# A change to a kernel

A Trainium2 kernel in raw Bass. Each change is traced through the code before it is run; then its result is given, and at the end why.

## The inputs

From the reference program:

~~~python
D_MODEL = 1024
BATCH = 1
SEQ = 1024
DEPTH = 2
DEC_BATCH = 8
DEC_SEQ = 4
PAST_LEN = 2048
PAGE_SIZE = 128
D_MIX = D_MODEL
H_A = 4
W_A = (3 * D_MIX) // 8
DV_A = W_A // H_A
DK_A = DV_A // 2
CHUNK_A = 128
POOL_WINDOWS = (2, 4, 8, 16)
G_B = 4
W_B = D_MIX // 4
CG_B = W_B // G_B
POOL_HIST = 15
DH_C = 64
W_C = D_MIX - W_A - W_B
H_C = W_C // DH_C
Q_BLOCK = 128
D_FF = 4 * D_MODEL
EPS = 1e-6
FGATE_BIAS_C = 3.0
IN_SIZES = (H_A * DK_A, H_A * DK_A, W_A, H_A, H_A, W_A, W_B, W_C, W_C, W_C, H_C)
N_IN = H_A * DK_A * 2 + W_A * 2 + H_A * 2 + W_B + W_C * 3 + H_C
kernel_name = "hymba_mlstm_pool_fox_decode_step"
_drawn_inputs = setup_inputs
def setup_inputs(seed: int = 0) -> dict:
    key = jax.random.key(seed)
    ks = jax.random.split(key, 26)
    f32 = jnp.float32
    def nrm(k, shape, s):
        return jax.random.normal(k, shape, f32) * s
    n_pages = PAST_LEN // PAGE_SIZE
    n_phys = (5 * DEC_BATCH * n_pages + 3) // 4
    page_table = jax.random.permutation(ks[0], n_phys)[:DEC_BATCH * n_pages].reshape(DEC_BATCH, n_pages).astype(jnp.int32)
    off_fa = col_offset(4)
    off_fc = col_offset(10)
    gate_off = jnp.zeros((N_IN,), f32)
    gate_off = gate_off.at[off_fa:off_fa + H_A].set(jnp.linspace(3.0, 6.0, H_A))
    gate_off = gate_off.at[off_fc:off_fc + H_C].set(FGATE_BIAS_C)
    return {
        "x_prompt": nrm(ks[1], (BATCH, SEQ, D_MODEL), 1.0),
        "x_sample": nrm(ks[2], (DEC_BATCH, DEC_SEQ, D_MODEL), 1.0),
        "c_prompt": nrm(ks[3], (BATCH, D_MODEL), 1.0),
        "c_sample": nrm(ks[4], (DEC_BATCH, D_MODEL), 1.0),
        "cache_k": nrm(ks[5], (DEPTH, n_phys, PAGE_SIZE, H_C, DH_C), 1.0),
        "cache_v": nrm(ks[6], (DEPTH, n_phys, PAGE_SIZE, H_C, DH_C), 1.0),
        "cache_logf": jax.nn.log_sigmoid(nrm(ks[7], (DEPTH, n_phys, PAGE_SIZE, H_C), 1.0) + FGATE_BIAS_C),
        "page_table": page_table,
        "state_C": nrm(ks[8], (DEPTH, DEC_BATCH, H_A, DV_A, DK_A), 0.1),
        "state_n": nrm(ks[9], (DEPTH, DEC_BATCH, H_A, DK_A), 0.1),
        "state_m": nrm(ks[10], (DEPTH, DEC_BATCH, H_A), 0.5),
        "state_pool": nrm(ks[11], (DEPTH, DEC_BATCH, POOL_HIST, W_B), 1.0),
        "w_ada": nrm(ks[12], (DEPTH, D_MODEL, 6 * D_MODEL), 0.5 * D_MODEL ** -0.5),
        "b_ada": nrm(ks[13], (DEPTH, 6 * D_MODEL), 0.02),
        "g_norm1": 1.0 + nrm(ks[14], (DEPTH, D_MODEL), 0.05),
        "g_norm2": 1.0 + nrm(ks[15], (DEPTH, D_MODEL), 0.05),
        "w_in": nrm(ks[16], (DEPTH, D_MODEL, N_IN), D_MODEL ** -0.5),
        "b_in": nrm(ks[17], (DEPTH, N_IN), 0.02) + gate_off[None, :],
        "g_head_a": 1.0 + nrm(ks[18], (DEPTH, H_A, DV_A), 0.05),
        "w_pool": nrm(ks[19], (DEPTH, G_B, CG_B, CG_B), CG_B ** -0.5),
        "s_pool": 1.0 + nrm(ks[20], (DEPTH, W_B), 0.1),
        "w_out": nrm(ks[21], (DEPTH, D_MIX, D_MODEL), D_MIX ** -0.5),
        "w_up": nrm(ks[22], (DEPTH, D_MODEL, D_FF), D_MODEL ** -0.5),
        "w_down": nrm(ks[23], (DEPTH, D_FF, D_MODEL), D_FF ** -0.5),
        "g_final": 1.0 + nrm(ks[24], (D_MODEL,), 0.05),
    }
def setup_inputs(seed=0):
    import zlib
    import numpy as np
    out = dict(_drawn_inputs(seed))
    spreads = {}
    factors = {'cache_logf': 4.945, 'g_head_a': 8.0, 's_pool': 3.16}
    for name, (base, spread) in spreads.items():
        noise = np.random.default_rng([zlib.crc32(name.encode()), seed]).standard_normal(out[name].shape)
        drawn = base * np.exp(spread * noise) if base else spread * noise
        out[name] = __import__('jax').numpy.asarray(drawn.astype(out[name].dtype))
    for name, factor in factors.items():
        out[name] = (out[name] * factor).astype(out[name].dtype)
    return out
~~~

## The kernel

This version passes the check below. Parts that the changes do not touch are left out, as marked.

~~~python
import numpy as np
import concourse.bass as bass
from concourse import mybir
from concourse.alu_op_type import AluOpType as ALU
F32, F32R, I32, BF16 = mybir.dt.float32, mybir.dt.float32r, mybir.dt.int32, mybir.dt.bfloat16
ACT = mybir.ActivationFunctionType
AXX = mybir.AxisListType.X
P = 128
LAYERS, DM, DFF = 2, 1024, 4096
SEQ, NB, NT = 1024, 8, 4
NS = NB * NT
TOK = SEQ + NS
NCH, CW = 3, TOK // 3
KT = DM // P
# ... lines 15 to 24 left out
QA, KA, VA, GT, OA, U, QC, KC, VC, NF = 0, 2, 4, 7, 8, 11, 13, 16, 19, 22
# ... lines 26 to 38 left out
def trunk(nc, xT, cT, consts, suffix, params, g_final, w_first, first_params, w_ada, next_params, w_in, w_out, w_ff, state, hist, kv, lfT, pages,
# ... lines 40 to 51 left out
    ROW = TOK * 4
# ... lines 53 to 67 left out
    F = tile("F", [P, NF, TOK], F0)
# ... lines 69 to 71 left out
    raw = [tile(f"raw{s}", [P, KT, P], W0 + 4096 * s) for s in range(2)]
    whi = [tile(f"whi{s}", [P, KT, P], W0 + 4096 * (2 + s), F32R) for s in range(2)]
    wlo = [tile(f"wlo{s}", [P, KT, P], W0 + 4096 * (4 + s), F32R) for s in range(2)]
# ... lines 75 to 86 left out
    def sem(name):
        if name not in named:
            named[name] = nc.alloc_semaphore(name)
            sems.append(named[name])
        return named[name]
# ... lines 92 to 110 left out
    sq_last = [tile(f"square_last{s}", [P, TOK], F0 + (13 + s) * ROW) for s in range(2)]
    ss = tile("squares", [P, TOK], F0 + 12 * ROW)
# ... lines 113 to 119 left out
    SUMS = ("squared", "added")
    ROOTS = ("summed", "rooted", "inverted", "spread")
    HALVES = ("chain", "few", "scaled", "modded", "high", "low")
    def norm(name, parts):
        return {n: sem(f"{name}_{n}") for n in parts}
    def square(act, N, j, total, parts):
        if j >= 3:
            act.wait_ge(N["added"], j - 2)
        nc.scalar.activation(total[:] if j == 0 else parts[j % 2][:], x[:, j, :], ACT.Square).then_inc(N["squared"], 1)
    def add_square(dve, N, j, total, parts):
        if j == 0 or j == KT - 1:
            return
        dve.wait_ge(N["squared"], j + 1)
        if j >= 2:
            dve.wait_ge(N["added"], j - 1)
        nc.vector.tensor_tensor(total[:], total[:], parts[j % 2][:], ALU.add).then_inc(N["added"], 1)
    i_norm = norm("start", SUMS)
    i_in, i_x, i_con, i_cond, i_sig, i_cs = (sem(f"start_{n}") for n in ("loaded", "rows_in", "constants", "conditions", "sigmoid", "silu"))
    i_seg, i_scan, i_off, i_sum, i_out, i_suf = (sem(f"start_{n}") for n in ("segments", "scanned", "offsets", "sums", "sums_out", "suffix"))
    i_g = [sem(f"start_gathered{l}") for l in range(LAYERS)]
    a_loaded = [sem(f"start_ada{s}") for s in range(4)]
    a_done, a_taken, a_folded, a_moved, a_padded = (sem(f"start_ada_{n}") for n in ("done", "taken", "folded", "moved", "padded"))
    pages_n = lfT.shape[0] // LAYERS
    HP = HC * PG
    Glf = [tile(f"Glf{l}", [P, HC, PG], aH0 + 4 * HP * l) for l in range(LAYERS)]
    seg = tile("seg", [P, HC, PG], aH0 + 4 * HP * LAYERS)
    suf = tile("suf", [P, P], aH0 + 4 * HP * (LAYERS + 1))
# ... lines 147 to 160 left out
    def spread_roots(pe, N):
        pe.wait_ge(N["inverted"], 1)
        for half in range(2):
            for g in (half, 2 + half):
                r = slice(32 * g, 32 * g + 32)
                last = nc.tensor.matmul(PS[:, 6 + g // 2, NQ * half:NQ * (half + 1)], con[r, CONST["head"]][:, 0:P], rr[r, 0:NQ],
                                        start=True, stop=True, skip_group_check=True)
            if half == 0:
# ... lines 169 to 171 left out
            pe.wait_ge(N["spread"], half + 1)
# ... lines 173 to 183 left out
    def scale_rows(dve, N, sc, sh):
        link = chain_on(dve, N["chain"])
        def lower_half(k):
            dve.wait_ge(N["high"], k + 1)
            nc.vector.tensor_tensor(aL[:, k, 0:SEQ], plain[k % 4][:], aH[:, k, 0:SEQ].bitcast(F32), ALU.subtract).then_inc(N["low"], 1)
        def sample_columns():
# ... lines 190 to 195 left out
            link(nc.vector.tensor_copy(aH[:, :, SEQ:TOK], few[:]))
            nc.vector.tensor_tensor(aL[:, :, SEQ:TOK], few[:], aH[:, :, SEQ:TOK].bitcast(F32), ALU.subtract).then_inc(N["few"], 1)
        for k in range(KT):
# ... lines 199 to 205 stand in the diff
        lower_half(KT - 2)
        lower_half(KT - 1)
    def stream(name, source, spot=lambda n: n % 2, home=lambda n: (whi[n % 2], wlo[n % 2]), freed=lambda n: NCH * (n - 1) if n >= 2 else 0, landed_before=0):
        loaded = [sem(f"{name}_loaded{i}") for i in range(2)]
        s = {n: sem(f"{name}_{n}") for n in ("high", "split", "done", "room", "used")}
        def landed(n):
            return 16 * sum(spot(i) == spot(n) for i in range(landed_before, n + 1))
        def load(sp, n):
# ... lines 214 to 216 left out
            sp.dma_start(raw[spot(n)][:], source(n).rearrange("a p k n -> (a p) k n")).then_inc(loaded[spot(n)], 16)
        def split_high(pool, n):
            pool.wait_ge(loaded[spot(n)], landed(n))
            if freed(n):
                pool.wait_ge(s["done"], freed(n))
            nc.gpsimd.tensor_copy(home(n)[0][:], raw[spot(n)][:]).then_inc(s["high"], 1)
        def split_low(dve, n):
            wh, wl = home(n)
            dve.wait_ge(s["high"], n + 1)
            nc.vector.tensor_tensor(wl[:], raw[spot(n)][:], wh[:].bitcast(F32), ALU.subtract).then_inc(s["split"], 1)
        return s, load, split_high, split_low
    def part_product(p, part, k, high, low, home=None):
        wh, wl = home or (whi[p], wlo[p])
# ... lines 230 to 235 left out
        for part in range(NCH):
# ... lines 237 to 284 left out
    BLOCKS = 2 * KT // 2
    first = len(sems)
    i_norm.update(norm("norm1", ROOTS))
# ... lines 288 to 294 stand in the diff
        def _(sp):
# ... lines 296 to 301 stand in the diff
                for q in range(4):
                    sp.dma_start(past_sums[l, 8 * q:8 * q + HC].rearrange("h b (n s) -> (b n) h s", s=PG), Glf[l][q::4]).then_inc(i_out, 16)
            sp.dma_start(cs[:], cT).then_inc(i_cond, 16)
            with nc.allow_non_contiguous_dma(reason="one page a partition"):
                sp.dma_start(pcol[:], pages.rearrange("a n -> n a")).then_inc(i_cond, 16)
            ada(0)
# ... lines 308 to 318 stand in the diff
                for q in range(4):
# ... lines 320 to 328 stand in the diff
                sums_out(l)
            sp.dma_start(gfin[:], g_final).then_inc(i_in, 16)
# ... lines 331 to 334 left out
        def _(pool):
# ... lines 336 to 338 left out
            for l in range(LAYERS):
                pool.indirect_dma_start(out=Glf[l][:].rearrange("p h n -> p (h n)"), out_offset=None, in_=lfT,
                                        in_offset=bass.IndirectOffsetOnAxis(ap=pcol[:], axis=0),
# ... lines 342 to 345 left out
        def _(act):
            act.wait_ge(i_cond, 32)
            nc.scalar.activation(sig[:], cs[:].rearrange("p a b -> p (a b)"), ACT.Sigmoid).then_inc(i_sig, 1)
            for i in range(BLOCKS):
                act.wait_ge(a_done, i + 1)
                if i >= 2:
                    act.wait_ge(a_folded, i - 1)
# ... lines 353 to 362 stand in the diff
                pe.wait_ge(a_loaded[i % 4], 16 * (i // 4) + 16)
                if i >= 2:
# ... lines 365 to 380 left out
            def offsets(l):
                if l == 0:
                    pe.wait_ge(i_suf, 16)
                pe.wait_ge(i_scan, l + 1)
                nc.tensor.matmul(PS[:, 4, 8 * l:8 * l + HC], suf[:], Glf[l][:, :, PG - 1], start=True, stop=True).then_inc(i_off, 1)
            pe.wait_ge(a_padded, 2)
            for i in range(BLOCKS):
# ... lines 388 to 394 left out
                if i == SUMMED_AT:
                    pe.wait_ge(i_norm["added"], KT - 2)
                    pe.wait_ge(i_norm["squared"], KT)
                    sum_squares(pe, i_norm, ss, sq_last[(KT - 1) % 2])
                if i == SPREAD_AT:
                    spread_roots(pe, i_norm)
            fold(BLOCKS - 1)
        @block.vector
        def _(dve):
# ... lines 404 to 418 left out
            for i in range(BLOCKS):
# ... lines 420 to 424 left out
                if i in OFFSETS_AT:
                    l = OFFSETS_AT[i]
# ... lines 427 to 441 stand in the diff
            dve.wait_ge(a_padded, 3)
            dve.wait_ge(i_w["split"], 2)
# ... lines 444 to 460 left out
    def phase_norm(S, N, first, dest, sc, sh):
# ... lines 462 to 474 left out
        def spread(pe, ph):
            w = WIDE[ph] // 4
            pe.wait_ge(N["inverted"], first + ph + 1)
            for half in range(2):
# ... lines 479 to 483 left out
                pe.wait_ge(N["spread"], 2 * (first + ph) + half + 1)
# ... lines 485 to 502 left out
        def low(dve, ph, k):
            dve.wait_ge(N["high"], KT * (first + ph) + k + 1)
            r = prompt(ph)
            nc.vector.scalar_tensor_tensor(dl[:, k, r], buffer(ph, k)[:, 0:tokens(ph)], mod[:, sh + k, 0:1], dh[:, k, r].bitcast(F32),
                                           ALU.add, ALU.subtract).then_inc(N["low"], 1)
        def samples(dve, link):
# ... lines 509 to 516 left out
            nc.vector.tensor_tensor(dl[:, :, SEQ:TOK], few_[:], dh[:, :, SEQ:TOK].bitcast(F32), ALU.subtract).then_inc(N["few"], 1)
# ... lines 518 to 528 left out
    NPAN = len(ORDER)
# ... lines 530 to 561 left out
    def projection(l):
        begun = l > 0
        s, load, split_high, split_low = stream("in", lambda n: w_in[l * NPAN + n:l * NPAN + n + 1], spot=lambda n: n % 2 if n < 6 else 0,
# ... lines 565 to 567 left out
        biased, spilled, gated, zeroed, par_loaded = (sem(f"in_{n}") for n in ("biased", "spilled", "gated", "zeroed", "parameters"))
        logs_done, rows_done, exped, turned_rows, cols_done = (sem(f"rows_{n}") for n in ("logs", "ready", "exp", "turned", "columns"))
        row_store, pool_load, pool_store, late_load, late_store = (sem(f"in_{n}") for n in ("rows_out", "history", "pool_out", "state", "late_out"))
        averaged, pooled, mixed_pool, tails = (sem(f"pool_{n}") for n in ("averaged", "product", "moved", "tails"))
        names = ("query", "scores", "maxima", "clipped", "exp", "masked", "weighted", "out", "decay", "scaled", "values", "valued",
                 "keys", "update", "state", "moved", "squares", "rooted", "normal", "heads", "joined")
        S = {n: sem(f"unit_{n}") for n in names}
        chain = sem("in_chain")
        cached, cacheable = sem("in_values_moved"), sem("in_values_turned")
# ... lines 577 to 580 left out
        ada_loaded = [sem(f"ada_loaded{i}") for i in range(3)]
        ada_rows, ada_taken, ada_folded, ada_moved, ada_clean = (sem(f"ada_{n}") for n in ("rows", "taken", "folded", "moved", "clean"))
# ... lines 583 to 596 left out
        with nc.Block() as block:
            @block.sync
            def _(sp):
                if begun:
                    sp.dma_start(par[:], params[bass.ds(l, 1)].rearrange("a p n -> (a p) n")).then_inc(par_loaded, 16)
                sp.dma_start(x_spill, x[:]).then_inc(spilled, 16)
                with nc.allow_non_contiguous_dma(reason="rows of 15"):
                    for j in range(2):
                        sp.dma_start(ext[:, j, :, 0:HIST], hist[bass.ds(l, 1), :, j].rearrange("a p b n -> (a p) b n")).then_inc(pool_load, 16)
# ... lines 606 to 609 left out
                for n in range(2, NPAN):
# ... lines 611 to 613 left out
                    for g in loads_at.get(n, ()):
                        for i in groups[g][1]:
                            load_ada(i)
                    if n == 8:
                        sp.wait_ge(rows_done, 2)
                        sp.dma_start(o_lf[bass.ds(l, 1)].rearrange("a p n -> (a p) n"), LC[0:HC, :]).then_inc(row_store, 16)
                        sp.dma_start(o_m[bass.ds(l, 1)].rearrange("a p n -> (a p) n"), mtrow[0:HA, SEQ - 1:SEQ]).then_inc(row_store, 16)
                        with nc.allow_non_contiguous_dma(reason="32 values"):
                            sp.dma_start(o_ms[bass.ds(l, 1)].rearrange("a p n -> (a p) n"), sam(mtrow)[:, :, NT - 1]).then_inc(row_store, 16)
                        sp.wait_ge(tails, 1)
                        sp.dma_start(o_pool[bass.ds(l, 1)].rearrange("a p b n -> (a p) b n"), tail[:]).then_inc(pool_store, 16)
                        for j in range(2):
                            sp.dma_start(o_pools[bass.ds(l, 1), :, j].rearrange("a p b n -> (a p) b n"), ext[:, j, :, NT:NT + HIST]).then_inc(pool_store, 16)
                sp.wait_ge(S["query"], CH + 1)
                sp.wait_ge(S["scaled"], CH + 1)
                sp.dma_start(C0[:], state[bass.ds(l, 1)].rearrange("a p b n -> (a p) b n")).then_inc(late_load, 16)
                sp.wait_ge(S["state"], CH)
                for e in range(2):
                    sp.dma_start(o_C[bass.ds(l, 1), 64 * e:64 * e + 64].rearrange("a p b n -> (a p) b n"),
                                 CT[64 * e:64 * e + 64].rearrange("p (b e) n -> p b e n", e=2)[:, :, e]).then_inc(late_store, 16)
                sp.wait_ge(s["room"], NCH * 18)
                sp.dma_start(o_k[bass.ds(l, 1)].rearrange("a p b n -> (a p) b n"), F[:, KC:KC + 3, :]).then_inc(late_store, 16)
# ... lines 636 to 643 stand in the diff
                    ch, n = UNITS[u]
                    pool.wait_ge(S["exp"], u + 1)
                    v_ = E[u % 2][0:n, :].rearrange("p (h t) -> p h t", h=HA)[:, :, 0:n]
# ... lines 647 to 655 left out
                split_high(pool, 2)
# ... lines 657 to 659 left out
                nc.gpsimd.tensor_copy(F[32:32 + HA, GT, :], F[96:96 + HA, QA, :]).then_inc(gated, 1)
                pool.wait_ge(gated, 1)
                nc.gpsimd.tensor_copy(F[0:HA, GT, :], F[32:32 + HA, QA, :]).then_inc(gated, 1)
                pool.wait_ge(gated, 2)
                pool.wait_ge(s["room"], 2 * NCH)
                nc.gpsimd.tensor_copy(F[64:64 + HC, GT, :], F[32:32 + HC, QA + 1, :]).then_inc(gated, 1)
                pool.wait_ge(gated, 3)
                for n in range(3, START):
                    split_high(pool, n)
# ... lines 669 to 675 left out
                split_high(pool, START)
                for n in range(START, NPAN):
                    if n + 1 < NPAN:
                        split_high(pool, n + 1)
# ... lines 680 to 872 left out
            def _(act):
# ... lines 874 to 884 left out
                def pool_moved(j):
                    act.wait_ge(pooled, j + 1)
                    nc.scalar.activation(three(F[:, U + j, :]), PS[:, 3:6, 0:CW], ACT.Identity, scale=par[:, PARAM["pool"]][:, j:j + 1]).then_inc(mixed_pool, 1)
# ... lines 888 to 943 left out
                for n in range(2, NPAN):
# ... lines 945 to 949 left out
                    if n == 14:
                        act.wait_ge(row_store, 48)
# ... lines 952 to 992 left out
            def _(dve):
# ... lines 994 to 1008 left out
                def maxima():
# ... lines 1010 to 1022 left out
                    nc.vector.tensor_tensor(w[:, SEQ:TOK].rearrange("p (b t) -> p b t", b=NB), sam(R3), end(sam(Mrow), NB, NT),
                                            ALU.subtract).then_inc(rows_done, 1)
# ... lines 1025 to 1027 left out
                    nc.vector.tensor_tensor(sam(arow), per_token(m0), sam(Mrow), ALU.subtract).then_inc(rows_done, 1)
# ... lines 1029 to 1033 left out
                def averages(j):
                    if j == 0:
# ... lines 1036 to 1039 left out
                        nc.vector.tensor_copy(tail[:], F[:, U:U + 2, SEQ - HIST:SEQ]).then_inc(tails, 1)
# ... lines 1041 to 1240 left out
    KVp = [tile(f"KVp{i}", [P, 2 * HC * DH], a) for i, a in enumerate(kv0)]
# ... lines 1242 to 1265 left out
    NU = len(units)
    chunks = lambda u: units[u][1] // 4 + 1
    LAST = 3 * NB - 1
    assert LAST + 2 == NU + 1
    slots = []
    def slot_table():
        def take(key, owner):
            slots.append((key, owner))
        for i in range(NU + 2):
            if i < NU and i % CH == 0:
# ... lines 1276 to 1286 stand in the diff
            if i >= 2:
                take(("mixed", i - 2), "act")
            if i == 0:
# ... lines 1290 to 1297 stand in the diff
    index = {key: i for i, (key, _) in enumerate(slots)}
    emptied = [sum(o == owner for _, o in slots[:i + 1]) for i, (_, owner) in enumerate(slots)]
    bank = {key: 4 + i % 4 for i, (key, _) in enumerate(slots)}
    piece = {}
    for u in range(NU):
        for e in range(2):
            for a in range(chunks(u)):
                piece[u, e, a] = len(piece)
    piece_user = [u for u, e, a in piece]
    def attention(l):
# ... lines 1308 to 1313 stand in the diff
        def is_full(eng, key):
            eng.wait_ge(S["filled"], index[key] + 1)
        def is_empty(eng, key):
# ... lines 1317 to 1321 left out
        with nc.Block() as block:
            @block.sync
            def _(sp):
                def sums_of(b):
                    rows = past_sums[bass.ds(l, 1), :, b].rearrange("a r (o n) -> (a r) o n", o=1).to_broadcast([32, NT, PAST // 4])
# ... lines 1327 to 1329 left out
                for i in range(NB * STEPS):
                    b, step = divmod(i, STEPS)
                    if step == 0 and b >= 3:
                        is_full(sp, ("past turned", b - 3))
                        sums_of(b)
                    if i >= RING:
                        sp.wait_ge(S["past_mixed"], i - RING + 1)
                    for q in range(GP):
                        n = b * PAGES + step * GP + q
                        page = sp.value_load(ptab[0:1, n:n + 1], min_val=0, max_val=kv.shape[1] - 1)
                        sp.dma_start(KVp[GP * (i % RING) + q][:], kv[bass.ds(l, 1), bass.ds(page, 1)].rearrange("a c p n -> (a c p) n"))\
# ... lines 1341 to 1347 stand in the diff
                nc.gpsimd.tensor_copy(future[:], c("tri")).then_inc(S["masks"], 1)
                nc.gpsimd.memset(Qb[:], 0.0).then_inc(S["zero"], 1)
# ... lines 1350 to 1353 left out
                for j in range(3):
                    for e in range(2):
                        r = hp(e)
                        h = 2 * j + e
                        nc.gpsimd.tensor_copy(Qb[r, :, j, h * NT:(h + 1) * NT], F[r, QC + j, SEQ:TOK].rearrange("p (b t) -> p b t", b=NB))\
# ... lines 1359 to 1366 left out
                for i in range(NU):
# ... lines 1368 to 1372 left out
                    b, part = divmod(i, 3)
# ... lines 1374 to 1376 left out
                    if part == 0:
                        pool.wait_ge(S["past_exp"], b + 1)
# ... lines 1379 to 1384 stand in the diff
                    for half in range(2):
                        for e in range(2):
                            key = ("forget", j, e, half)
                            has_room(pe, key)
                            nc.tensor.matmul(PS[:, bank[key], :], con[0:HC, CONST["head"]][:, (2 * j + e) * P:(2 * j + e + 1) * P],
                                             F[0:HC, GT, half * 512:(half + 1) * 512], start=True, stop=True).then_inc(S["filled"], 1)
                def query_key(i):
# ... lines 1392 to 1395 left out
                    for half in range(qb // 4 + 1):
                        m = min(512, n - 512 * half)
                        for e in range(2):
                            nc.tensor.matmul(PS[:, 2 * e + half, 0:m], F[hp(e), QC + j, qb * P:(qb + 1) * P],
                                             F[hp(e), KC + j, 512 * half:512 * half + m], start=True, stop=half < qb // 4)
# ... lines 1401 to 1404 left out
                def turn(u):
                    for e in range(2):
                        pe.wait_ge(S["scaled"], 2 * u + e + 1)
                        for a in range(chunks(u)):
                            key = ("turned", u, e, a)
# ... lines 1410 to 1413 left out
                def mixed(u):
                    j, qb = units[u]
                    key = ("mixed", u)
# ... lines 1417 to 1459 left out
                def past_mixed(b):
                    key = ("past mixed", b)
                    has_room(pe, key)
                    is_empty(pe, ("past turned", b))
                    for step in range(STEPS):
                        i = b * STEPS + step
                        for q in range(GP):
                            last = nc.tensor.matmul(PS[32 * q:32 * q + 32, bank[key], 0:HC * DH], PTs[b % 2][:, step, 32 * q:32 * q + 32],
                                                    KVp[GP * (i % RING) + q][:, HC * DH:2 * HC * DH], start=step == 0,
                                                    stop=step == STEPS - 1 and q < GP - 1, skip_group_check=True)
                        last.then_inc(S["past_mixed"], 1)
                    is_empty(pe, ("new turned", b))
                    nc.tensor.matmul(PS[96:128, bank[key], 0:HC * DH], PTn[b % 2][:, 96:128], vC[0:NS, CH, :], start=False, stop=True,
                                     skip_group_check=True).then_inc(S["filled"], 1)
# ... lines 1474 to 1494 left out
                for i in range(NU + 2):
                    if i < NU:
# ... lines 1497 to 1505 stand in the diff
                        mixed(i - 2)
                    if i == 0:
# ... lines 1508 to 1515 stand in the diff
                        turn_weights()
                    if i == LAST + 2:
                        pick()
            def turned_copy(eng, copy, name, u):
                for e in range(2):
                    for a in range(chunks(u)):
                        key = ("turned", u, e, a)
                        if slots[index[key]][1] == name:
                            is_full(eng, key)
                            at_ = piece[u, e, a]
                            if at_ >= 6:
                                is_full(eng, ("mixed", piece_user[at_ - 6]))
                            m = min(4, units[u][1] + 1 - 4 * a)
                            copy(PT[at_ % 6][:, 0:m, :], PS[:, bank[key], 0:m * P].rearrange("p (k n) -> p k n", k=m)).then_inc(S[name], 1)
            @block.vector
            def _(dve):
                link = chain_on(dve, S["chain"])
                def forget(j):
# ... lines 1534 to 1539 stand in the diff
                def lows(i):
                    j, qb = units[i]
                    n = (qb + 1) * P
                    for e in range(2):
# ... lines 1544 to 1546 left out
                        if i >= 2:
                            is_full(dve, ("turned", i - 2, e, chunks(i - 2) - 1))
# ... lines 1549 to 1552 left out
                def new():
                    key = ("new",)
                    is_full(dve, key)
# ... lines 1556 to 1561 left out
                def scores(b):
                    key = ("scores", b)
                    is_full(dve, key)
# ... lines 1565 to 1570 left out
                def past_mixed(b):
                    key = ("past mixed", b)
                    is_full(dve, key)
                    if b:
                        dve.wait_ge(S["selected"], b)
                    mask = c("own").rearrange("p (h o) -> p h o", o=1).to_broadcast([P, HC, DH])
                    nc.vector.tensor_tensor(picked[:], PS[:, bank[key], 0:HC * DH].rearrange("p (h d) -> p h d", h=HC), mask, ALU.mult)\
                        .then_inc(S["dve"], 1)
                    is_empty(dve, key)
                    nc.vector.tensor_reduce(OsB[:, b, :], picked[:].rearrange("p h d -> p d h"), axis=AXX, op=ALU.add).then_inc(S["selected"], 1)
                def gather_stats():
                    key = ("stats",)
                    is_full(dve, key)
# ... lines 1584 to 1586 left out
                    nc.vector.tensor_tensor(four(share[:]), wide_top, four(both[:, 0, :]), ALU.subtract).then_inc(S["gap"], 1)
# ... lines 1588 to 1592 left out
                def pick_weights():
                    key = ("weights",)
                    is_full(dve, key)
# ... lines 1596 to 1600 left out
                def picked_out():
                    key = ("picked",)
                    is_full(dve, key)
                    link(nc.vector.tensor_copy(F[:, QC:QC + 3, SEQ:TOK].rearrange("p j (b t) -> p j b t", b=NB),
                                               PS[:, bank[key], 0:12 * NB].rearrange("p (b j t) -> p j b t", b=NB, j=3)))
                four = lambda a: a.rearrange("p (q r) -> p q r", q=4)
                wide_top = top[:].rearrange("p (o r) -> p o r", o=1).to_broadcast([NB, 4, 32])
                for i in range(NU + 2):
                    if i < NU:
# ... lines 1610 to 1632 stand in the diff
                copy = lambda out, in_: nc.scalar.activation(out, in_, ACT.Copy)
                def forget(j):
# ... lines 1635 to 1640 stand in the diff
                def exps(i):
                    n = (units[i][1] + 1) * P
                    for e in range(2):
# ... lines 1644 to 1646 left out
                def mixed(u):
                    j, qb = units[u]
                    key = ("mixed", u)
                    is_full(act, key)
                    copy(F[:, QC + j, qb * P:(qb + 1) * P], PS[:, bank[key], 0:P]).then_inc(S["act"], 1)
# ... lines 1652 to 1656 left out
                def past_turned(b):
                    key = ("past turned", b)
                    is_full(act, key)
                    if b >= 2:
                        is_full(act, ("past mixed", b - 2))
                    copy(PTs[b % 2][:], PS[:, bank[key], :].rearrange("p (k n) -> p k n", k=GP)).then_inc(S["act"], 1)
                    key = ("new turned", b)
                    is_full(act, key)
                    copy(PTn[b % 2][:], PS[0:NS, bank[key], 0:P]).then_inc(S["act"], 1)
                for i in range(NU + 2):
                    if i < NU:
# ... lines 1668 to 1670 left out
                    if 1 <= i <= NU:
                        turned_copy(act, copy, "act", i - 1)
                    b, part = divmod(i, 3)
# ... lines 1674 to 1682 left out
    def out_and_mlp(l):
# ... lines 1684 to 1710 left out
        s, load, split_high, split_low = stream("ff", lambda n: w_out[l * KT + n:l * KT + n + 1] if n < KT else
# ... lines 1712 to 1715 left out
        reload, high, late_high, mixed, chain, residual, stored = (sem(f"out_{n}") for n in
# ... lines 1717 to 1721 left out
        ada_single = sem("ada_loaded_single")
        ada_rows, ada_taken, ada_folded, ada_moved, ada_clean, nxt_loaded = (sem(f"ada_{n}") for n in ("rows", "taken", "folded", "moved", "clean", "next"))
# ... lines 1724 to 1729 left out
        with nc.Block() as block:
# ... lines 1731 to 1754 left out
                            sp.dma_start(y[:, k, COLS[ph]], out_rows[:, k, COLS[ph]]).then_inc(stored, 16)
                    sp.wait_ge(stored, 32 * KT)
            @block.gpsimd
# ... lines 1758 to 1765 stand in the diff
                    split_high(pool, part + 1)
                for n in range(4, KT):
                    split_high(pool, n)
                for n in range(KT, AHEAD):
                    split_high(pool, n)
            @block.tensor
            def _(pe):
# ... lines 1773 to 1786 left out
                def third(n, part, operands, tile_ready=None, half=None):
                    for k in range(KT):
# ... lines 1789 to 1791 left out
                        if half and k == 4:
                            half()
# ... lines 1794 to 1832 left out
                by_phases(0, (hH, hL), lambda part, k: pe.wait_ge(mixed, KT * part + k + 1))
# ... lines 1834 to 1862 left out
            def _(act):
# ... lines 1864 to 1905 left out
                for k in range(KT):
                    nc.scalar.activation(hH[:, k, cut(0)], F[:, MIX[k], cut(0)], ACT.Copy).then_inc(high, 1)
# ... lines 1908 to 1927 left out
            def _(dve):
# ... lines 1929 to 1941 left out
                def mix_low(part, k):
# ... lines 1943 to 1946 left out
                    nc.vector.tensor_tensor(hL[:, k, cut(part)], F[:, MIX[k], cut(part)], hH[:, k, cut(part)].bitcast(F32), ALU.subtract).then_inc(mixed, 1)
# ... lines 1948 to 1963 left out
                def add_part(run, ph, j):
# ... lines 1965 to 1972 left out
                    nc.vector.tensor_tensor(t, t, S[f"square{j % 2}"][:, 0:WIDE[ph]], ALU.add).then_inc(N["added"], 1)
# ... lines 1974 to 1980 left out
                def by_phases(run):
# ... lines 1982 to 1984 left out
                    for ph in range(2):
                        for j in range(KT):
                            beside = tiles_beside.get(j, ()) if ph else ()
                            if ph and j == 1:
                                invert(dve, 0)
                            if ph and not final:
                                for k in tiles_beside.get(j - 1, ()):
# ... lines 1992 to 1997 left out
                            if ph == 0:
# ... lines 1999 to 2001 left out
                                if j + 2 < KT:
                                    split_low(dve, START_OF[run] + j + 2)
                            if ph and j in (1, 2) and not final:
                                split_low(dve, START_OF[run] + KT + j - 1)
                    if not final:
# ... lines 2007 to 2014 stand in the diff
                dve.sem_inc(s["used"], KT)
                mid[3](dve, 1)
                mid[7](dve, link)
                for g in range(FF_GROUPS):
                    for j in range(KT):
# ... lines 2020 to 2022 left out
                        if n == KT:
                            split_low(dve, n + 2)
# ... lines 2025 to 2027 left out
                        nc.vector.tensor_tensor(aL[:, j, :], t, aH[:, j, :].bitcast(F32), ALU.subtract).then_inc(s["used"], 1)
                        if n > KT:
                            split_low(dve, n + 2)
                    if g < last_group:
                        for j in range(KT):
# ... lines 2033 to 2037 left out
                            split_low(dve, n + 2)
# ... lines 2039 to 2187 left out
~~~

## The check

Each version is built for the chip and then run in the instruction-level simulator with its race detector on. The run must end, and the outputs must be finite and agree with the reference within bounds. A version can fail by a data race, a semaphore race, a deadlock, NaN or inf, wrong values, a read of memory that it has not written, or a refusal by the build. The simulator fills memory that was never written with NaN and refuses most reads of bytes that still belong to an earlier tile. The race detector takes semaphore waits and drains, with what follows from them, as order. Queue order serves between TensorE's matmuls and transposes, except in the row-tile case below; on another engine it does not order a compute instruction's write after an earlier compute instruction's read, whatever the distance. It also counts as data races, when nothing orders them, two engines on one PSUM bank and 32-partition quadrant, reads included; two matmuls from different row tiles of one tiling mode into one bank and quadrant; and two Pool instructions in which different Q7 cores both read or both write the same 16 partitions, the cores being counted from each operand's start partition. A wait on an engine's compute instruction covers its earlier compute instructions. Most reads of SBUF or PSUM bytes last written under another tensor's name are refused, padding included.

## Change 1, to the kernel above

~~~diff
--- before.py
+++ after.py
@@ -199,7 +199,7 @@
             if k >= 4:
                 dve.wait_ge(N["low"], k - 3)
             nc.vector.tensor_tensor(two(plain[k % 4][:]), two(x[:, k, 0:SEQ]), PS[:, 6:8, :], ALU.mult).then_inc(N["scaled"], 1)
-            if k == 1:
+            if k == 0:
                 sample_columns()
             if k >= 2:
                 lower_half(k - 2)
@@ -288,7 +288,8 @@
     i_par = sem("in_parameters")
     i_w, first_load, first_high, first_low = stream("in", lambda n: w_in[n:n + 1])
     TURN = [BLOCKS // 2 + i for i in range(BLOCKS // 2)] + list(range(BLOCKS // 2))
-    SUMMED_AT, SPREAD_AT = 6, 7
+    SUMMED_AT, SPREAD_AT = 5, 6
+    squared_after = {1: (0, 1, 2, 3), 2: (4, 5), 3: (6, 7)}
     OFFSETS_AT = {2: 0, 3: 1}
     with nc.Block() as block:
         @block.sync
@@ -296,6 +297,7 @@
             def ada(i):
                 if i >= 4:
                     sp.wait_ge(a_done, i - 3)
+                    sp.wait_ge(a_loaded[(i - 2) % 4], 16 * ((i - 2) // 4 + 1))
                 sp.dma_start(wada[i % 4][:], w_first[TURN[i]]).then_inc(a_loaded[i % 4], 16)
             def sums_out(l):
                 sp.wait_ge(i_sum, l + 1)
@@ -308,11 +310,14 @@
             sp.dma_start(con[:], consts).then_inc(i_con, 16)
             sp.dma_start(nxt[:], first_params).then_inc(i_con, 16)
             ada(1)
+            sp.dma_start(suf[:], suffix).then_inc(i_suf, 16)
             for half in range(2):
                 k = slice(KT // 2 * half, KT // 2 * (half + 1))
+                sp.wait_ge(a_loaded[half], 16)
                 sp.dma_start(x[:, k, :], xT[:, k, :]).then_inc(i_x, 16)
-            sp.dma_start(suf[:], suffix).then_inc(i_suf, 16)
+            sp.wait_ge(i_x, 16)
             ada(2)
+            sp.wait_ge(i_x, 32)
             ada(3)
             sp.wait_ge(i_seg, 3)
             for l in range(LAYERS):
@@ -320,9 +325,9 @@
                     sp.dma_start(past_sums[l, 8 * q + HC:8 * q + 8].rearrange("r b n -> r (b n)"), none[:]).then_inc(i_out, 16)
             ada(4)
             ada(5)
+            first_load(sp, 0)
             ada(6)
-            for n in range(2):
-                first_load(sp, n)
+            first_load(sp, 1)
             ada(7)
             sp.dma_start(par[:], params[0]).then_inc(i_par, 16)
             for l in range(LAYERS):
@@ -353,10 +358,9 @@
                 nc.scalar.activation(first_rows[i % 2][:], PS[:, i % 2, 0:256], ACT.Copy).then_inc(a_taken, 1)
                 if i == SUMMED_AT:
                     root(act, i_norm)
-                if 2 <= i <= 5:
-                    act.wait_ge(i_x, 16 if i <= 3 else 32)
-                    for j in (2 * i - 4, 2 * i - 3):
-                        square(act, i_norm, j, ss, sq_last)
+                for j in squared_after.get(i, ()):
+                    act.wait_ge(i_x, 16 if j < KT // 2 else 32)
+                    square(act, i_norm, j, ss, sq_last)
         @block.tensor
         def _(pe):
             def rows(i):
@@ -427,15 +431,15 @@
                     dve.wait_ge(i_off, l + 1)
                     o = PS[:, 4, 8 * l:8 * l + HC].rearrange("p (h o) -> p h o", o=1).to_broadcast([P, HC, PG])
                     nc.vector.tensor_tensor(Glf[l][:], Glf[l][:], o, ALU.add).then_inc(i_sum, 1)
-                if 2 <= i <= 5:
-                    for j in (2 * i - 4, 2 * i - 3):
-                        add_square(dve, i_norm, j, ss, sq_last)
+                for j in squared_after.get(i + 1, ()):
+                    add_square(dve, i_norm, j, ss, sq_last)
                 if i == BLOCKS // 2 - 1:
                     dve.wait_ge(a_moved, BLOCKS // 2)
                     scale_and_gain(SC1, nxt[:, NEXT["g1"]]).then_inc(a_padded, 1)
-                if i == SUMMED_AT:
+                if i == SUMMED_AT - 1:
                     dve.wait_ge(i_norm["rooted"], 1)
                     nc.vector.reciprocal(rr[:], rr[:]).then_inc(i_norm["inverted"], 1)
+                if i == BLOCKS - 2:
                     for n in range(2):
                         first_low(dve, n)
             dve.wait_ge(a_moved, BLOCKS)
@@ -636,8 +640,8 @@
                 sp.wait_ge(S["state"], CH + 1)
                 sp.dma_start(o_Cs[bass.ds(l, 1)].rearrange("a p b n -> (a p) b n"), C0[:]).then_inc(late_store, 16)
                 sp.wait_ge(s["room"], NCH * NPAN)
-                sp.dma_start(o_v[bass.ds(l, 1)].rearrange("a p b n -> (a p) b n"), F[:, VC:VC + 3, :]).then_inc(late_store, 16)
-                sp.wait_ge(late_store, 80)
+                sp.dma_start(o_v[bass.ds(l, 1)].rearrange("a p b n -> (a p) b n"), F[:, VC:VC + 3, :]).then_inc(row_store, 16)
+                sp.wait_ge(late_store, 64)
             @block.gpsimd
             def _(pool):
                 def mask(u):
@@ -1276,11 +1280,13 @@
                 for half in range(2):
                     for e in range(2):
                         take(("forget", i // CH, e, half), "act" if e else "dve")
+            b, part = divmod(i, 3)
+            if b < NB and part == 2:
+                take(("past mixed", b), "dve")
             if 1 <= i <= NU:
                 for e in range(2):
                     for a in range(chunks(i - 1)):
                         take(("turned", i - 1, e, a), "act" if (a + e) % 2 == 0 else "dve")
-            b, part = divmod(i, 3)
             if b < NB and part == 1:
                 take(("past turned", b), "act")
                 take(("new turned", b), "act")
@@ -1290,8 +1296,6 @@
                 take(("new",), "dve")
             if b < NB and part == 0:
                 take(("scores", b), "dve")
-            if b < NB and part == 1:
-                take(("past mixed", b), "dve")
             if i >= LAST:
                 take((("stats",), ("weights",), ("picked",))[i - LAST], "dve")
     slot_table()
@@ -1308,6 +1312,8 @@
         names = ("filled", "act", "dve", "qk", "low", "exp", "shares", "scaled", "chain", "zero", "query", "cumulated", "fill", "min", "past_exp", "pad",
                  "past_mixed", "gap", "share", "weights", "selected", "masks")
         S = {n: sem(f"fox_{n}") for n in names}
+        values_out = sem("in_rows_out")
+        out_loaded, out_high, out_split = [sem(f"ff_loaded{n}") for n in range(2)], sem("ff_high"), sem("ff_split")
         lfl = [sem(f"fox_sums{i}") for i in range(3)]
         kvl = [sem(f"fox_kv{i}") for i in range(RING)]
         hp = lambda e: slice(64 * e, 64 * e + 64)
@@ -1341,7 +1347,7 @@
                             .then_inc(kvl[i % RING], 16)
                 is_full(sp, ("turned", NU - 2, 1, chunks(NU - 2) - 1))
                 for n in range(2):
-                    sp.dma_start(raw[n][:], w_out[bass.ds(l * KT + n, 1)].rearrange("a p k n -> (a p) k n")).then_inc(sem(f"ff_loaded{n}"), 16)
+                    sp.dma_start(raw[n][:], w_out[l * KT + n]).then_inc(out_loaded[n], 16)
             @block.gpsimd
             def _(pool):
                 nc.gpsimd.tensor_copy(one_hot[:], ident).then_inc(S["masks"], 1)
@@ -1379,6 +1385,10 @@
                         nc.gpsimd.tensor_copy(PN[:, b, NT * b:NT * b + NT], LFb[b % 3][:, QW - NT:QW]).then_inc(S["pad"], 1)
                     if part == 1 and b + 1 < NB:
                         fill(b + 1)
+                for n in range(2):
+                    pool.wait_ge(out_loaded[n], 16)
+                    is_full(pool, ("turned", NU - 1, n, chunks(NU - 1) - 1))
+                    nc.gpsimd.tensor_copy(whi[n][:], raw[n][:]).then_inc(out_high, 1)
             @block.tensor
             def _(pe):
                 def forget(j):
@@ -1497,9 +1507,11 @@
                         if i % CH == 0:
                             forget(i // CH)
                         query_key(i)
+                    b, part = divmod(i, 3)
+                    if b < NB and part == 2:
+                        past_mixed(b)
                     if 1 <= i <= NU:
                         turn(i - 1)
-                    b, part = divmod(i, 3)
                     if b < NB and part == 1:
                         past_turned(b)
                     if i >= 2:
@@ -1508,8 +1520,6 @@
                         new()
                     if b < NB and part == 0:
                         scores(b)
-                    if b < NB and part == 1:
-                        past_mixed(b)
                     if i == LAST:
                         turn_stats()
                     if i == LAST + 1:
@@ -1534,6 +1544,8 @@
                     for half in range(2):
                         key = ("forget", j, 0, half)
                         is_full(dve, key)
+                        if j == 0 and half == 0:
+                            dve.wait_ge(values_out, 64)
                         if j and half == 0:
                             dve.wait_ge(S["low"], 2 * CH * j)
                         nc.vector.tensor_copy(Fb[:, 0, half * 512:(half + 1) * 512], PS[:, bank[key], :]).then_inc(S["dve"], 1)
@@ -1610,23 +1622,26 @@
                         if i % CH == 0:
                             forget(i // CH)
                         lows(i)
+                    b, part = divmod(i, 3)
+                    if b < NB and part == 2:
+                        past_mixed(b)
                     if 1 <= i <= NU:
                         turned_copy(dve, nc.vector.tensor_copy, "dve", i - 1)
                     if i < NU:
                         dve.wait_ge(S["exp"], 2 * i + 2)
                         nc.vector.reciprocal(sums[:, i % 4, :], sums[:, i % 4, :]).then_inc(S["shares"], 1)
-                    b, part = divmod(i, 3)
                     if i == 0:
                         new()
                     if b < NB and part == 0:
                         scores(b)
-                    if b < NB and part == 1:
-                        past_mixed(b)
                     if i == LAST:
                         gather_stats()
                     if i == LAST + 1:
                         pick_weights()
                     if i == LAST + 2:
+                        is_full(dve, ("mixed", max(u for at_, u in enumerate(piece_user) if at_ % 6 < 2)))
+                        dve.wait_ge(out_high, 1)
+                        nc.vector.tensor_tensor(wlo[0][:], raw[0][:], whi[0][:].bitcast(F32), ALU.subtract).then_inc(out_split, 1)
                         picked_out()
             @block.scalar
             def _(act):
@@ -1635,6 +1650,8 @@
                     for half in range(2):
                         key = ("forget", j, 1, half)
                         is_full(act, key)
+                        if j == 0 and half == 0:
+                            act.wait_ge(values_out, 64)
                         if j and half == 0:
                             act.wait_ge(S["low"], 2 * CH * j)
                         copy(Fb[:, 1, half * 512:(half + 1) * 512], PS[:, bank[key], :]).then_inc(S["act"], 1)
@@ -1758,8 +1775,6 @@
             def _(pool):
                 def mix_high(part, k):
                     nc.gpsimd.tensor_copy(hH[:, k, cut(part)], F[:, MIX[k], cut(part)]).then_inc(late_high, 1)
-                split_high(pool, 0)
-                split_high(pool, 1)
                 for part in range(1, NCH):
                     for k in range(KT):
                         mix_high(part, k)
@@ -2007,8 +2022,8 @@
                         low(dve, 0, KT - 1)
                 for k in range(KT):
                     mix_low(0, k)
-                    if k < 2:
-                        split_low(dve, k)
+                    if k == 3:
+                        split_low(dve, 1)
                 for k in range(KT):
                     mix_low(1, k)
                 by_phases(0)
~~~

### Trace

1. The hunks in order:
   - `scale_rows` runs `sample_columns()` at k=0.
   - `SUMMED_AT, SPREAD_AT` become 5, 6, and `squared_after` is new.
   - `ada(i)` gains a wait on `a_loaded[(i-2)%4]`. The `suf`, `x`, `ada` and `first_load` DMAs are reordered.
   - ACT squares now run at i=1..3, and DVE adds at i=0..2. The reciprocal runs at DVE i=4, and `first_low` at i=6.
   - The store of `o_v` counts on `row_store`, and SP's last wait becomes `late_store` 64.
   - "past mixed" moves from the end of part 1 to before "turned" in part 2, in the slot table, PE and DVE.
   - Attention waits `values_out` 64 in both `forget`s. It also makes `whi[0..1]` (Pool) and `wlo[0]` (DVE).
   - `out_and_mlp` drops `split_high` 0 and 1, and `split_low` 0. `split_low(1)` moves to k=3.

2. `sample_columns` at k=0. It writes `few`, `aH[:, :, SEQ:TOK]` and `aL[:, :, SEQ:TOK]`, the sample columns only, while `lower_half` writes `0:SEQ`. Its first lines are left out. Its printed writes do not meet those of the k loop, and `lower_half(0)` still begins at k=2.

3. SP's start order. Does any new wait lack an earlier issue?
   - x half 0 waits `a_loaded[0]`≥16 (`ada(0)` issued) and half 1 waits `a_loaded[1]`≥16 (`ada(1)` issued).
   - `i_x` 16 and then 32 follow both x DMAs.
   - `ada(4)` waits `a_loaded[2]`≥16, `ada(5)` `a_loaded[3]`≥16, `ada(6)` `a_loaded[0]`≥32 (`ada(4)`), and `ada(7)` `a_loaded[1]`≥32 (`ada(5)`). All are issued before.
   - `first_load` 0 comes after `ada(5)`; its waits are in left-out lines. The printed `freed` is 0 for n<2.

   Two x DMAs share `i_x`, and a wait at 16 can in principle be met by parts of both. The kernel that passes has the same two DMAs on the same queue and the same ACT wait at 16. The new SP wait at 16 only paces `ada(2)`, so it adds no data read.

4. Squares. ACT i=1 makes j=0..3, i=2 makes 4,5 and i=3 makes 6,7. DVE i=0 adds j=1,2,3 (j=0 returns at once), i=1 adds 4,5, and i=2 adds 6.
   - At j=3 ACT waits `added`≥1. That is the add of j=1, which waits `squared`≥2, already given. DVE reaches it after its i=0 move, which needs fold(0). That in turn needs ACT's copy at i=0, not the end of ACT i=1.
   - At j=6 DVE waits `squared`≥7 from ACT i=3, which needs `a_done` 4 and `a_folded` 2. PE's rows(3) precede any move of DVE i=3.
   - x chunks 0..3 wait 16, and 4..7 wait 32.
   - Buffers: square j reuses `parts[j%2]` after `added`≥j-2, the add of j-2. That is exact.

5. Can the reciprocal at DVE i=4 stall the ring? It waits `rooted`, made by ACT i=5 after `a_done` 6 and `a_folded` 4. PE i=5 needs `added`≥6 (DVE i=2) and `squared`≥8 (ACT i=3), then sums. fold(4) needs ACT's copy 4, and DVE's move 4 comes before the reciprocal. The spread on PE at i=6 waits `inverted`, already on its way. `first_low` stays at i=6, since BLOCKS is 8. The bank of `sum_squares` is left out, so its distance from bank 4's readers cannot be checked here.

6. Projection counts. `late_store` gets two o_C, one o_k and one o_Cs: 4×16 = 64, as now waited. `row_store` gets 3×16 = 48, then o_v makes 64. Can o_v's increments satisfy ACT's `row_store` 48 early? o_v is issued only after `room` reaches NCH·NPAN, beyond the panels that follow ACT's n==14 wait. No.

7. o_v now reads `F[:, VC:VC+3]` into the attention block. `sem("in_rows_out")` returns the same cached semaphore, so `values_out` 64 means all four stores. DVE and ACT wait for it before the first write of `Fb[:,0]` and `Fb[:,1]`. Whether another attention tile, such as a `KVp` at a `kv0` address, lies on VC rows is in left-out lines. The printed writes to F there are QC rows, and K's rows were stored under the 64. No clear between the blocks is printed; `ff_loaded` already crosses a block boundary in the same way.

8. Slot order at iteration i.
   - Table: forget, past mixed (part 2), turned(i-1), past/new turned (part 1), mixed(i-2), new, scores, then stats, weights or picked.
   - PE: forget, query_key, past_mixed, turn, past_turned, mixed, new, scores.
   - DVE: forget, lows, past_mixed, turned_copy, new, scores.

   All three agree, and `emptied` counts follow. Trip i=2 (b=0): `past_mixed(0)` needs ACT's past and new turned from i=1. Trip i=23: `past_mixed(7)` comes before stats in all three lists.

9. Could a bank wait circle? Past mixed needs the slot four back emptied. In part 2 the preceding slots are the last turned piece of i-1, past turned, new turned and mixed(i-3), so four back is that turned piece. Its copy needs at most a mixed already issued. Turned pieces s..s+3 follow; piece s+3 needs s-1, the past mixed, which DVE empties before its turned copies. mixed at s+4 needs piece s only. The KV ring also holds: scores(b) at 3b follows past_mixed(b-1) at 3b-1, so SP's `past_mixed` waits are met before the pages are needed.

10. Early `whi`/`wlo`. SP loads `raw[n]` after turned(22, e=1). Pool waits `out_loaded[n]`≥16, then turned(23, n, last), and writes `whi[n]`. The addresses of the attention tiles on the weight buffers' bytes are left out, but 4096-byte buffers by unit parity and e fit these waits. `wlo[0]` is 4096 bytes, which two PT pieces of 2048 bytes would fill. DVE waits the last mixed user of PT slots 0 and 1, and `out_high`≥1, which carries the landing of `raw[0]`. At i=25 PE issues mixed(23) before `pick`, so there is no cycle. `w_out[l*KT+n]` is [P, KT, P], as `raw` is.

11. Handover. `ff_high` arrives at 2 and `ff_split` at 1. `split_low(1)` waits `high`≥2 and makes 2. `split_high(2)` later makes 3. The counts equal the old ones. PE's panel 1 gets its split after mix_low(0,3), which does not wait on panel 1.

12. Ranking. Nothing printed fails. The riskiest access is o_v's read of VC rows running into attention; `values_out` 64 before both halves of `Fb` closes what is visible. Tile placement remains the residual risk, as a data race. The forecast is a pass.

Verdict before the run: it passes the check (chance of passing: 77 in 100).

### Result

The version failed with a semaphore race.

~~~text
SemaphoreRace: SP (I-138) waits for semaphore $103 start_rows_in >= 16, which can be met by SP (I-134) (incremented it to 16) and also by SP (I-136) (incremented it to 32): on hardware the wait may pass after either.
~~~

## Trying a fix

SP's wait at I-138 asks `start_rows_in`, which is `i_x`, for 16. The x DMA of half 0 (I-134) took it to 16 and that of half 1 (I-136) to 32. The change put `sp.wait_ge(i_x, 16)` behind both DMAs. Half 1 waits only for `a_loaded[1]`, so its increments follow neither that wait nor half 0's increments, and 16 may be a mixture. Step 3 saw this and dismissed it as pacing. ACT's wait at 16, moved to i=1, is open to the same mixture and guards real reads: `a_done` 2 needs only `ada(1)`. The repair must put half 1's increment after half 0's 16. Waiting before half 1 is issued serves both waits, needs no new semaphore, and still holds `ada(2)` behind half 0.

~~~diff
--- before.py
+++ after.py
@@ -315,6 +315,7 @@
                 k = slice(KT // 2 * half, KT // 2 * (half + 1))
                 sp.wait_ge(a_loaded[half], 16)
+                if half:
+                    sp.wait_ge(i_x, 16)
                 sp.dma_start(x[:, k, :], xT[:, k, :]).then_inc(i_x, 16)
-            sp.wait_ge(i_x, 16)
             ada(2)
             sp.wait_ge(i_x, 32)
~~~

When SP waits for 16, only half 0 has been issued, and half 1's increments are ordered after that count, so ACT's wait at 16 is safe too. The wait at 32 is for both. No count changes and no cycle arises, since half 0 needs only `ada(0)`. The remaining risk is a second fault in the change's other parts: the early `whi` and `wlo` writes, the `o_v` read that runs into attention, or the bank of `sum_squares`, all resting on left-out lines. Chance of passing: 70 in 100.

The patched version passed the check.

The run confirms that the race on `i_x` is gone and that no later fault showed; the patched version was not run on a chip. The patch cures the fault: half 1 is issued only once half 0 has landed, which orders ACT's wait at 16 too. It gives up the overlap of the two x loads, and `ada(2)` is still issued after half 1. The wait at 32 is unchanged. The try's "must" is too strong: a semaphore for each half, with the waits of SP and ACT divided between the two, would also remove the mixture.

## Why change 1 failed

The deciding rule is the checker's. An increment that a wait did not count is safe when it is ordered after the wait, or after the increments that the wait counted; half 1's was ordered after neither.

The Trainium skill's DMA page gives the ground: a DMA's 16 is the sum of separate engine completions, so two DMAs in flight on one semaphore can fill a count before the first has landed.

Before the change SP had no wait on `i_x` here. ACT first waited for 16 at i=2, behind `a_done` 3 and so behind the landing of `ada(2)`, issued after both halves. No run shows whether that is why the check accepted it.

The SP wait itself only paces `ada(2)`, which does not touch `x`. ACT's wait guards reads of `x`, and by that page a chip could square rows that have not landed (not run).

The trace in hindsight. Step 3 reached the fault and let it go: "in principle be met by parts of both". It excused the wait because the passing kernel has the two DMAs and ACT's 16, and because the wait "only paces `ada(2)`". A semaphore race needs no data read, and the wait was new. The printed order, two increments of `i_x` and then a wait for the first value, showed it.

The likeness was also inexact: change 1 moves ACT's first wait for 16 from i=2 to i=1 (`squared_after`). The DMA page does not let the issue order of the passing kernel stand in for a wait on the first DMA's own completion. Step 12's "Nothing printed fails" rests on step 3 and is false with it.

Step 9 also miscounts. In part 2 the turned pieces taken just before past turned come on trip i-1 and belong to u = i-2, so its "i-1" holds only as a trip number. At i=8, where `i % CH == 0` (24 units over three values of j make CH 8), four forget slots come between, so four back is a forget slot. At i=2 there is no mixed(i-3). Nor do four turned pieces always follow: a unit for which `chunks` is 1 has two, and the mixed slot behind them then needs the slot just before past mixed, not "piece s". The message shows no fault there, and the patched version passed with that slot order.

To carry over. When a change adds a wait for an intermediate count on a semaphore that several DMAs raise, check that the increments it does not count are ordered after the wait or after the increments it counts, even if the wait merely paces other loads. Issuing the later DMA behind a wait for that count gives this order; a semaphore of its own for each DMA makes it unnecessary.
